# A change to a kernel

A Trainium2 kernel in Tile. Each change is traced through the code before it is run; then its result is given, and at the end why.

## The inputs

From the reference program:

~~~python
D_MODEL = 1024
BATCH = 1
SEQ = 128
DEPTH = 2
DEC_BATCH = 1
DEC_SEQ = 512
PAST_LEN = 128
GRID_W = 64
GROUP_W = D_MODEL // 4
HEAD_DIM = 64
DA_HEADS = GROUP_W // HEAD_DIM
DA_QK = HEAD_DIM // 2
DA_V = HEAD_DIM
MLA_HEADS = GROUP_W // HEAD_DIM
MLA_NOPE = HEAD_DIM
MLA_ROPE = HEAD_DIM // 2
MLA_V = HEAD_DIM
MLA_Q_LORA = GROUP_W
MLA_KV_LORA = GROUP_W // 2
NA_HEADS = GROUP_W // HEAD_DIM
NA_DIM = HEAD_DIM
NA_KR = 8
NA_KC = 16
CONV_CH = GROUP_W
CONV_W = 31
D_FF = 4 * D_MODEL
ROPE_BASE = 10000.0
QBLK = 128
EPS = 1e-6
N_MOD = 6
IN_SIZES = (2 * DA_HEADS * DA_QK, 2 * DA_HEADS * DA_QK, DA_HEADS * DA_V,
            MLA_Q_LORA, MLA_KV_LORA, MLA_ROPE,
            NA_HEADS * NA_DIM, NA_HEADS * NA_DIM, NA_HEADS * NA_DIM,
            2 * CONV_CH)
IN_COLS = sum(IN_SIZES)
IN_OFFSETS = tuple(int(o) for o in np.cumsum(IN_SIZES)[:-1])
MIX_OUT = DA_HEADS * DA_V + MLA_HEADS * MLA_V + NA_HEADS * NA_DIM + CONV_CH
~~~

The reference program's inputs, by name, type and shape:

~~~text
x_prompt: float32 [1, 128, 1024]
x_sample: float32 [1, 512, 1024]
c: float32 [1, 1024]
cache_da_k: float32 [1, 2, 4, 128, 64]
cache_da_v: float32 [1, 2, 4, 128, 64]
cache_mla_ckv: float32 [1, 2, 128, 128]
cache_mla_krope: float32 [1, 2, 128, 32]
cache_na_k: float32 [1, 2, 4, 128, 64]
cache_na_v: float32 [1, 2, 4, 128, 64]
c_ctx: float32 [1024]
w_mod: float32 [2, 1024, 6144]
b_mod: float32 [2, 6144]
g_norm_mix: float32 [2, 1024]
g_norm_ff: float32 [2, 1024]
w_in: float32 [2, 1024, 2464]
da_lambda_q1: float32 [2, 32]
da_lambda_k1: float32 [2, 32]
da_lambda_q2: float32 [2, 32]
da_lambda_k2: float32 [2, 32]
g_da_subln: float32 [2, 64]
g_mla_q: float32 [2, 256]
w_mla_qup: float32 [2, 256, 384]
g_mla_kv: float32 [2, 128]
w_mla_kvup: float32 [2, 128, 512]
na_rpb: float32 [2, 4, 15, 31]
conv_dw: float32 [2, 31, 256]
conv_b: float32 [2, 256]
conv_ln_g: float32 [2, 256]
conv_ln_b: float32 [2, 256]
w_out: float32 [2, 1024, 1024]
w_ff1: float32 [2, 1024, 4096]
w_ff2: float32 [2, 4096, 1024]
g_final: float32 [1024]
~~~

## The kernel

This version passes the check below. Parts that the changes do not touch are left out, as marked.

~~~python
import math
import numpy as np
import concourse.bass as bass
import concourse.tile as tile
from concourse import mybir
F32 = mybir.dt.float32
F32R = mybir.dt.float32r
AF = mybir.ActivationFunctionType
ALU = mybir.AluOpType
AX = mybir.AxisListType
L = 2
T = 640
NLAT = 512
KEYS = 768
EPS = 1e-6
HALF = ((0, 320), (320, 640))
TABLE_LN = "natural_log_exp_and_others"
# ... lines 18 to 20 left out
MLA_SCALE = 96 ** -0.5
# ... lines 22 to 24 left out
SH1, SC1, G1, SH2, SC2, G2 = range(6)
# ... lines 26 to 43 left out
END = object()
PROGRAM = "S0 mx0 | T2 ev2 ex0 sc1 | PV3 oc3 |".split()
class Builder:
    def __init__(self, tc, sb, ps, d):
# ... lines 48 to 50 left out
        self.gb = [ps.tile([128, 512], F32, name=f"g{i}") for i in range(2)]
        self.sb = [ps.tile([128, 1024], F32, name=f"s{i}") for i in range(3)]
        self.pti = self.fi = self.gi = self.si = self.ti = self.ei = self.oi = self.smi = 0
        self.bg, self.credit = [], 0
        self.x = self.F("x", 0, 8, T)
        rope = self.F("rope", 0, 2, 512)
        self.cosT, self.sinT = rope[:, 0], rope[:, 1]
        self.ident = self.F("ident", 0, 128)
        self.ones = self.F("ones", 0, 128)
        self.bones = self.F("bones", 0, 128)
        self.eps = self.F("eps", 0, 1)
        self.mods = self.F("mods", 0, 2, 2, 48)
        self.gs = self.F("gs", 0, 2, 2, 8)
        self.cb = self.F("c", 0, 2, 1024)
        self.acc = self.F("mla", 6144, T)
        self.rn = self.F("mla", 8704, T)
# ... lines 67 to 72 stand in the diff
    def _view(self, arena, at, shape):
        n = int(np.prod(shape))
        v = arena[:, at // 4:at // 4 + n]
# ... lines 76 to 80 left out
    def F(self, name, off, *shape):
        return self._view(self.fa, F_AT[name] + off, shape)
    def R(self, name, off, *shape):
# ... lines 84 to 90 stand in the diff
    def tmp(self, n=320):
        if n <= 320:
            self.ti += 1
            return self.F("tmp", 1280 * (self.ti % 4), n)
        self.ti = (self.ti // 2 + 1) * 2
# ... lines 96 to 101 stand in the diff
        self.smi += 1
        return self.F("sm", 16 * (self.smi % 16), n)
    def col(self, l, c, n=1):
        return self.F("cols", (l * NCOL + c) * 4, n)
    def mod(self, l, v, which):
        return self.mods[:, l, v, which * 8:which * 8 + 8]
    def split(self, hi, lo, src, lo_eng=None):
        nc = self.nc
        nc.scalar.copy(hi, src)
        (lo_eng or nc.gpsimd).tensor_tensor(out=lo, in0=src, in1=hi.bitcast(F32), op=ALU.subtract)
# ... lines 112 to 129 left out
    def w_get(self):
        n = self.w_n
        self.w_n += 1
        return self.w_hl(n)
    def w_done(self):
        self.w_cut()
# ... lines 136 to 140 left out
    def piece(self, ps, w, kt, cols, mv, t0, t1, m=128):
        for k in range(kt):
            self.mm3(ps, (w[0][:, k, cols:cols + m], w[1][:, k, cols:cols + m]),
                     (mv[0][:, k, t0:t1], mv[1][:, k, t0:t1]), k == 0, k == kt - 1)
# ... lines 145 to 150 left out
    def tick(self, ns=0, steps=1):
        for _ in range(steps):
            for ch in list(self.chains):
                if next(ch, END) is END:
                    self.chains.remove(ch)
        self.fill(ns)
    def finish_chains(self):
        while self.chains:
            self.tick()
    def drain(self, left=0):
        while len(self.bg) > left:
            self.bg.pop(0)[1]()
    def mod_load(self, l, j, slot, eng):
# ... lines 164 to 173 stand in the diff
        for v in range(2):
            nc.vector.tensor_tensor(out=self.mod(l, v, which), in0=self.mod(l, v, which),
                                    in1=self.col(l, C_BMOD + which * 8, 8), op=ALU.add)
    def mod_gain(self, l, site):
        nc = self.nc
        which, g = (SC1, C_GMIX) if site == 0 else (SC2, C_GFF)
        for v in range(2):
            nc.vector.scalar_tensor_tensor(out=self.gs[:, site, v], in0=self.mod(l, v, which), scalar=1.0,
                                           in1=self.col(l, g, 8), op0=ALU.add, op1=ALU.mult)
    def sumsq(self, m, h):
        nc = self.nc
        t0, t1 = HALF[h]
        acc = self.acc[:, t0:t1]
        if m == 0:
            nc.scalar.activation(acc, self.x[:, m, t0:t1], AF.Square)
        else:
            sq = self.tmp()
            nc.scalar.activation(sq, self.x[:, m, t0:t1], AF.Square)
            nc.gpsimd.tensor_tensor(out=acc, in0=acc, in1=sq, op=ALU.add)
    def rsq(self, out, src, scale):
        nc = self.nc
        p = src.shape[0]
        nc.scalar.activation(out, src, AF.Ln, bias=self.eps[:p], scale=scale)
        nc.scalar.activation(out, out, AF.Exp, scale=-0.5)
    def spans(self, h):
        t0, t1 = HALF[h]
        if t1 <= NLAT:
            return [(0, t0, t1)]
        return [(0, t0, NLAT), (1, NLAT, t1)]
# ... lines 203 to 209 stand in the diff
        return r
    def norm(self, l, site, h):
        nc = self.nc
        t0, t1 = HALF[h]
        r = self.rms_r(h)
        yield
        sh = SH1 if site == 0 else SH2
        prev = None
        def low(k, t):
            for v, a, b in self.spans(h):
                nc.vector.scalar_tensor_tensor(out=self.hl[:, k, a:b], in0=t[:, a - t0:b - t0],
                                               scalar=self.mod(l, v, sh)[:, k:k + 1],
                                               in1=self.hh[:, k, a:b].bitcast(F32), op0=ALU.add, op1=ALU.subtract)
        for k in range(8):
            t = self.tmp()
            for v, a, b in self.spans(h):
                u = t[:, a - t0:b - t0]
                nc.vector.scalar_tensor_tensor(out=u, in0=self.x[:, k, a:b], scalar=self.gs[:, site, v, k:k + 1],
                                               in1=r[:, a - t0:b - t0], op0=ALU.mult, op1=ALU.mult)
                nc.scalar.activation(self.hh[:, k, a:b], u, AF.Identity, bias=self.mod(l, v, sh)[:, k:k + 1])
            if prev:
                low(*prev)
            prev = (k, t)
            if k < 7:
                yield
        low(*prev)
    def resid(self, l, which, m, h, ps):
        nc = self.nc
        t0, _ = HALF[h]
# ... lines 239 to 264 left out
    def conv_finish(self, l, dst):
# ... lines 266 to 270 left out
        ps = [self.g(), self.g()]
        for b, (u0, u1, _) in enumerate(seq):
# ... lines 273 to 285 left out
        ps = [self.g(), self.g()]
        for b, (u0, u1, t0) in enumerate(seq):
            for c in range(2):
                nc.tensor.matmul(ps[b][:, 0:u1 - u0], self.ones, z[c][:, t0:t0 + u1 - u0], start=c == 0, stop=c == 1)
        for b, (u0, u1, t0) in enumerate(seq):
            self.rsq(r[:, t0:t0 + u1 - u0], ps[b][:, 0:u1 - u0], 1.0 / 256)
        yield
        for c in range(2):
            for u0, u1, t0 in seq:
                nc.vector.tensor_tensor(out=z[c][:, t0:t0 + u1 - u0], in0=y[c][:, u0:u1], in1=r[:, t0:t0 + u1 - u0],
                                        op=ALU.mult)
            nc.vector.tensor_scalar(out=z[c], in0=z[c], scalar1=lnh[:, 0, c:c + 1], scalar2=lnh[:, 1, c:c + 1],
                                    op0=ALU.mult, op1=ALU.add)
            yield
        nc.scalar.preload_act_table_set(TABLE_TANH)
# ... lines 301 to 306 stand in the diff
        yield
        for c in range(2):
            src = z[c][:, 0:512].rearrange("p (r w) -> p w r", r=8)
            hi, lo = (a[:, c, 0:512].rearrange("p (w r) -> p w r", r=8) for a in dst)
# ... lines 311 to 327 stand in the diff
        wv = tuple(a.rearrange("p (k c) -> p k c", c=128) for a in w)
        for h, (t0, t1) in enumerate(HALF):
            ps = self.g()
            self.piece(ps[0:m, 0:320], wv, 8, 0, (self.hh, self.hl), t0, t1, m)
            if h == 1:
                self.w_done()
            evac(h, ps)
            self.tick(3200 - busy)
    def conv_evac(self, l, c, part):
        nc = self.nc
        def evac(h, ps):
# ... lines 339 to 344 left out
            nl = min(t1, NLAT) - t0
# ... lines 346 to 353 left out
    def in_conv(self, l):
        nc = self.nc
        ws = [self.w_get(), self.w_get()]
        wv = [tuple(a.rearrange("p (k c) -> p k c", c=128) for a in w) for w in ws]
        evs = [self.conv_evac(l, 0, "b"), self.conv_evac(l, 0, "a")]
        for h, (t0, t1) in enumerate(HALF):
            for i in range(2):
                ps = self.g()
                self.piece(ps[:, 0:320], wv[i], 8, 0, (self.hh, self.hl), t0, t1)
                if h == 0 and i == 0:
                    for _ in self.norm(l, 0, 1):
                        pass
                    nc.scalar.preload_act_table_set(TABLE_TANH)
                if h == 1:
                    self.w_done()
# ... lines 369 to 371 left out
        nc.scalar.preload_act_table_set(TABLE_LN)
    def v(self, name):
        return self.A(0 if name == "na" else 6144, 6, 256)
    def in_v(self, l, name):
# ... lines 376 to 382 stand in the diff
            for j in range(5):
                for k in range(4):
                    kk = part * 4 + k
                    tk = slice(j * 128, j * 128 + 128)
                    self.mm3(acc[j], (self.hh[:, kk, tk], self.hl[:, kk, tk]), (wv[0][:, k], wv[1][:, k]),
                             kk == 0, kk == 7)
                if part == 1:
                    nc.scalar.copy(v[:, 5 if j == 4 else j], acc[j])
                self.tick(1000)
            self.w_done()
# ... lines 393 to 397 left out
    def na_evac(self, l, p, kind):
        nc = self.nc
        def evac(h, ps):
# ... lines 401 to 405 left out
            nl = min(t1, NLAT) - t0
# ... lines 407 to 411 left out
    def da_evac(self, l, p, kind):
        nc = self.nc
        def evac(h, ps):
            t0, t1 = HALF[h]
            dst = self.qk_q("da", p) if kind == "q" else self.qk_k("da", p)
            nl = min(t1, NLAT) - t0
            if t1 > NLAT:
                c0 = 512 if kind == "q" else 640
                nc.scalar.copy(dst[:, c0:c0 + 128], ps[:, nl:320])
                if kind == "k":
                    nc.sync.dma_start(self.d["dak"][l, :, p], dst[:, 640:768])
            self.rope(dst[:, t0:t0 + nl], ps[:, 0:nl], t0, nl)
# ... lines 424 to 430 stand in the diff
        for s in srcs:
            sq = self.tmp(n)
# ... lines 433 to 447 stand in the diff
        nc.sync.dma_start(ckv[:, 512:640], self.d["cckv"][l])
        nc.sync.dma_start(kr[64:96, 512:640], self.d["ckr"][l])
        def ev_q(i):
            def evac(h, ps):
                t0, t1 = HALF[h]
                nc.scalar.copy(qd[:, i, t0:t1], ps[:, 0:320])
            return evac
        def ev_kv(h, ps):
            t0, t1 = HALF[h]
            nl = min(t1, NLAT) - t0
            nc.scalar.copy(ckv[:, t0:t0 + nl], ps[:, 0:nl])
            if t1 > NLAT:
                nc.scalar.copy(ckv[:, 640:768], ps[:, nl:320])
        def ev_kr(h, ps):
            t0, t1 = HALF[h]
            nl = min(t1, NLAT) - t0
            if t1 > NLAT:
                nc.scalar.copy(kr[64:96, 640:768], ps[64:96, nl:320])
                nc.sync.dma_start(self.d["mkr"][l], kr[64:96, 640:768])
            self.rope(kr[64:96, t0:t0 + nl], ps[64:96, 0:nl], t0, nl, rows=slice(64, 96))
        def lora():
            for t0, t1 in HALF:
                yield from self.lora_norm([qd[:, 0, t0:t1], qd[:, 1, t0:t1]],
                                          [self.col(l, C_GQ), self.col(l, C_GQ + 1)], 1.0 / 256)
                yield
            for t0, t1 in ((0, 256), (256, 512), (640, 768)):
# ... lines 474 to 484 stand in the diff
    def turn_out(self, u):
        self.pti += 1
        n = u["nb"] * 128
        u["pt"] = self.A(12288 + 2560 * (self.pti % 2), n)
        self.nc.scalar.copy(u["pt"], u["t"][:, 0:n])
    def pv(self, u, p, vals):
        u["o"] = self.g()[:, 0:128]
        for b, v in enumerate(vals):
            self.nc.tensor.matmul(u["o"], v[:, p * 128:p * 128 + 128] if v.shape[1] > 128 else v, u["pt"][:, b * 128:b * 128 + 128],
                                  start=b == 0, stop=b == len(vals) - 1)
    def o_copy(self, u, h, i, row):
# ... lines 496 to 520 left out
    def na_unit(self, l, h, i, orow):
        nc = self.nc
        p, r0 = h // 2, 64 * (h % 2)
        rows = slice(r0, r0 + 64)
        q = self.qk_q("na", p)[rows, i * 128:i * 128 + 128]
        k = self.qk_k("na", p)[rows]
        v = self.v("na")
        nk = 128 if i == 4 else 384
        u = {"nb": nk // 128}
        def S():
            sl = self.slot()
            u["s_"], u["t"] = sl[:, 0:nk], sl[:, 512:1024]
            if i == 4:
                nc.tensor.matmul(sl[:, 0:128], q, k[:, 640:768], start=True, stop=True)
                return
            nxt, prv = 128 * min(i + 1, 3), 128 * max(i, 1) - 64
            step = abs(prv - nxt)
            lo = min(nxt, prv)
            pair = k[:, lo:lo + 2 * step].rearrange("p (a b) -> p a b", b=step)[:, ::-1 if prv < nxt else 1, 0:64]
            nc.tensor.matmul(sl[:, 0:128], q, pair, start=True, stop=True)
            nc.tensor.matmul(sl[:, 128:256], q, k[:, i * 128:i * 128 + 128], start=True, stop=True)
            nc.tensor.matmul(sl[:, 256:384], q, k[:, 512:640], start=True, stop=True)
        def mx():
            m = u["m"] = self.small()
            if i == 4:
                nc.vector.tensor_reduce(out=m, in_=u["s_"], axis=AX.X, op=ALU.max, negate=True)
            else:
                kind = (0, 1, 1, 2)[i]
                nc.vector.tensor_tensor_reduce(out=u["s_"], in0=u["s_"], in1=self.na_bias(kind), scale=-1.0,
                                               scalar=3e38, op0=ALU.add, op1=ALU.min, accum_out=m)
                if i != 1 and h < 3:
# ... lines 552 to 559 stand in the diff
            "ev": lambda: self.turn_out(u),
            "PV": lambda: self.pv(u, p, [v[:, 5]] if i == 4 else [self.edge(p)[:, i], v[:, i], v[:, 4]]),
            "oc": lambda: self.o_split(u, h, i),
        }
    def mla_unit(self, l, h, i, orow):
        nc = self.nc
        q = self.mq[0:96, h, i * 128:i * 128 + 128]
        k = self.mk[0:96, h]
        v = self.v("na")
        nk = 128 if i == 4 else T
        u = {"nb": nk // 128}
        def S():
            sl = self.slot()
            u["s_"], u["t"] = sl[:, 0:nk], sl
            if i == 4:
                nc.tensor.matmul(sl[:, 0:128], q, k[:, 640:768], start=True, stop=True)
            else:
                nc.tensor.matmul(sl[:, 0:512], q, k[:, 0:512], start=True, stop=True)
                nc.tensor.matmul(sl[:, 512:640], q, k[:, 512:640], start=True, stop=True)
        def mx():
            m = u["m"] = self.small()
# ... lines 581 to 588 stand in the diff
            "ev": lambda: self.turn_out(u),
            "PV": lambda: self.pv(u, h // 2, [v[:, 5]] if i == 4 else [v[:, j] for j in range(5)]),
            "oc": lambda: self.o_split(u, h, i),
# ... lines 592 to 609 stand in the diff
            for b in range(4):
                to = slice(32 * b, 32 * b + 32)
                nc.sync.dma_start(sq[to], (qh, qh, ql, ql)[b][rows])
                nc.sync.dma_start(sk[to], (kh, kl, kh, kl)[b][rows])
    def da_unit(self, l, h, i, orow):
        nc = self.nc
        v = self.v("da")
        st = [self.stk(2 * (h % 2) + c) for c in range(2)]
        nk = 128 if i == 4 else T
        sq = self.F("sq", 40 * (h // 2 % 2), 5, 2)
        u = {"nb": nk // 128}
        def S():
            sl = [self.slot(), self.slot()]
            u["t"] = self.slot()
            u["s_"] = [a[:, 0:nk] for a in sl]
            for c in range(2):
                q, k = st[c][0][:, i * 128:i * 128 + 128], st[c][1]
                if i == 4:
                    nc.tensor.matmul(sl[c][:, 0:128], q, k[:, 640:768], start=True, stop=True)
                else:
                    nc.tensor.matmul(sl[c][:, 0:512], q, k[:, 0:512], start=True, stop=True)
                    nc.tensor.matmul(sl[c][:, 512:640], q, k[:, 512:640], start=True, stop=True)
        def mx():
            u["m"] = [self.small() for _ in range(2)]
            for c in range(2):
# ... lines 635 to 642 stand in the diff
            s = u["s"]
            r = self.small()
            nc.vector.reciprocal(r, s[:, 1:2])
            nc.vector.scalar_tensor_tensor(out=r, in0=r, scalar=self.F("lam", 4 * l, 1), in1=s[:, 0:1],
                                           op0=ALU.mult, op1=ALU.mult)
            e1, e2 = u["ee"]
            u["e"] = e1
            nc.vector.scalar_tensor_tensor(out=e1, in0=e2, scalar=r, in1=e1, op0=ALU.mult, op1=ALU.add)
            nc.gpsimd.tensor_scalar(out=sq[:, i, h % 2:h % 2 + 1], in0=s[:, 0:1], scalar1=s[:, 0:1], scalar2=64.0 * EPS,
                                    op0=ALU.mult, op1=ALU.mult)
        return {
            "S": S, "mx": mx, "ex": ex, "sc": sc, "T": lambda: self.turn(u),
            "ev": lambda: self.turn_out(u),
# ... lines 656 to 713 stand in the diff
        width = 128 * mt
        def one(wv, m, mm, h):
            t0, t1 = HALF[h]
            ps = self.g()
            for k in range(kt):
                a, b = mv[k // 2]
                self.mm3(ps[:, 0:320], (wv[0][:, k, mm * 128:mm * 128 + 128], wv[1][:, k, mm * 128:mm * 128 + 128]),
                         (a[:, k % 2, t0:t1], b[:, k % 2, t0:t1]), k == 0, k == kt - 1)
            return ps
        def after(m, h, ps):
            self.resid(l, G1, m, h, ps)
            if last:
                self.sumsq(m, h)
        if last:
            ws = [tuple(a.rearrange("p (k c) -> p k c", c=width) for a in self.w_get()) for _ in range(ngran)]
            for h in range(2):
                for gi, wv in enumerate(ws):
                    for mm in range(mt):
                        m = gi * mt + mm
                        ps = one(wv, m, mm, h)
                        if h == 1 and mm == mt - 1:
                            self.w_done()
                        after(m, h, ps)
                        yield
            return
        for gi in range(ngran):
            wv = tuple(a.rearrange("p (k c) -> p k c", c=width) for a in self.w_get())
            for mm in range(mt):
                for h in range(2):
                    m = gi * mt + mm
                    ps = one(wv, m, mm, h)
                    if mm == mt - 1 and h == 1:
# ... lines 746 to 778 stand in the diff
                ps = self.g()
                wc = slice(p * 128, p * 128 + 128)
                self.mm3(ps[:, 0:384], (w[0][:, wc], w[1][:, wc]), (cn[0][:, c0:c0 + 384], cn[1][:, c0:c0 + 384]), True, True)
                nc.scalar.copy(self.mk[0:64, 2 * p, c0:c0 + 384], ps[0:64, 0:384])
                nc.vector.tensor_copy(self.mk[0:64, 2 * p + 1, c0:c0 + 384], ps[64:128, 0:384])
                yield
        v = self.v("na")
        for j in range(6):
            ps = self.g()[:, 0:256]
            tk = slice(j * 128, j * 128 + 128)
            self.mm3(ps, (cn[0][:, tk], cn[1][:, tk]), (w[0][:, 256:512], w[1][:, 256:512]), True, True)
            if j == 5:
# ... lines 791 to 796 stand in the diff
        return self._view(self.hd, 0, (4, T)), self._view(self.hd, 10240, (4, T))
    def ff1_half(self, wv, c, m, h):
        t0, t1 = HALF[h]
        ps = self.g()
        self.piece(ps[:, 0:320], wv, 8, 0, (self.hh, self.hl), t0, t1)
        return ps
    def ff1_after(self, ps, c, m, h):
        nc = self.nc
        hi, lo = self.hid(c)
        t0, t1 = HALF[h]
# ... lines 807 to 812 left out
    def ff1(self, c, m):
        wv = tuple(a.rearrange("p (k c) -> p k c", c=128) for a in self.w_get())
# ... lines 815 to 832 left out
        t0, t1 = HALF[h]
        ps = self.g()
# ... lines 835 to 840 left out
    def ff2(self, l, c, q, last):
        wv = tuple(a.rearrange("p (k c) -> p k c", c=256) for a in self.w_get())
# ... lines 843 to 870 left out
    def silu_c(self):
        nc = self.nc
        half = self.F("mla", 0, 1024)
# ... lines 874 to 878 left out
    def start(self):
# ... lines 880 to 882 left out
        ring = [self.F("conv", 4096 * s, 1024) for s in range(8)]
        js = list(range(8, 16)) + list(range(0, 8))
        engs = [nc.sync, nc.scalar]
        for i in range(8):
            self.mod_load(0, js[i], ring[i], engs[i % 2])
        for l in range(L):
            nc.gpsimd.dma_start(self.F("cols", l * NCOL * 4, NCOL), d["cols"][l])
        for k in range(8):
            nc.gpsimd.dma_start(self.x[:, k], d["xT"][:, k])
# ... lines 892 to 897 stand in the diff
                self.mod_load(0, js[i + 8], ring[i % 8], nc.sync)
        nc.sync.dma_start(self.F("ones", 0, 256), d["cst"][:, 1152:1408])
        for _ in range(3):
            self.w_dma()
        nc.sync.dma_start(self.F("rope", 0, 1152), d["cst"][:, 0:1152])
# ... lines 903 to 923 left out
            nc.vector.tensor_scalar(out=self.F("gda", 4 * l, 1), in0=self.col(l, C_GSUB), scalar1=1.0 - init, scalar2=None,
                                    op0=ALU.mult)
    def mod_jobs(self, l, whichs, ring):
        js = [w * 8 + i for w in whichs for i in range(8)]
        n = len(ring)
        state = {"loaded": 0}
        def load():
            i = state["loaded"]
            if i < len(js):
                self.mod_load(l, js[i], ring[i % n], self.nc.sync)
                state["loaded"] += 1
        def job(i):
            if i == 0:
                for _ in range(n):
                    load()
            self.mod_dot(l, js[i], ring[i % n])
            load()
            if js[i] % 8 == 7:
                self.mod_bias(l, js[i] // 8)
                if js[i] // 8 == SC2:
                    self.mod_gain(l, 1)
        return [(2300, lambda i=i: job(i)) for i in range(len(js))]
    def mix(self, l):
        nc, d = self.nc, self.d
        dwh = self.F("dwh", 0, 62)
        nc.vector.tensor_scalar(out=dwh, in0=self.col(l, C_DW, 62), scalar1=0.5, scalar2=None, op0=ALU.mult)
        nc.vector.tensor_scalar(out=self.F("lnh", 0, 4), in0=self.col(l, C_LNG, 4), scalar1=0.5, scalar2=None, op0=ALU.mult)
        self.conv_zero()
        if l == 0:
            for _ in self.norm(l, 0, 0):
# ... lines 954 to 1011 stand in the diff
        if l == 0:
            self.bg = self.mod_jobs(l, [G2], ring) + self.bg
        for c in range(9):
            if c == 1:
                self.drain(min(later, len(self.bg)))
            for q in range(4):
# ... lines 1018 to 1023 left out
                if (c, q) == (8, 1):
                    self.drain()
                    nc.scalar.preload_act_table_set(TABLE_LN)
                    if l + 1 < L:
                        self.mod_gain(l + 1, 0)
                        chain = self.norm(l + 1, 0, 0)
# ... lines 1030 to 1032 left out
                    else:
                        chain = self.final(0)
# ... lines 1035 to 1037 left out
                        for _ in self.final(1):
                            pass
                    return
    def final(self, h):
        nc = self.nc
        gf = self.F("gfin", 0, 8)
        t0, t1 = HALF[h]
        r = self.rms_r(h)
        yield
        for k in range(8):
            nc.vector.scalar_tensor_tensor(out=self.x[:, k, t0:t1], in0=self.x[:, k, t0:t1], scalar=gf[:, k:k + 1],
# ... lines 1049 to 1066 stand in the diff
            for l in range(L):
                with self.tc.tile_pool(name=f"att{l}", bufs=1) as pool:
                    self.at = pool.tile([128, OVER // 4], F32, name=f"at{l}")
                    self.mix(l)
                with self.tc.tile_pool(name=f"ff{l}", bufs=1) as pool:
                    self.hd = pool.tile([128, OVER // 4], F32R, name=f"hd{l}")
                    self.ff(l)
_INS = {
    "xT": (128, 8, T), "cc": (2, 1024), "wg": (L, NGRAN, 128, 1024), "wmod": (L, 48, 128, 1024), "cols": (L, 128, NCOL),
# ... lines 1076 to 1082 left out
def _constants():
    tok = np.arange(NLAT)
    pos = np.stack([tok % 8, tok // 8]).astype(np.float32)
# ... lines 1086 to 1091 left out
    return np.concatenate([np.tile(cos, (4, 1)), np.tile(sin, (4, 1)), np.eye(128), np.ones((128, 128)), blk],
                          axis=1).astype(np.float32)
# ... lines 1094 to 1110 left out
def _layout(a):
# ... lines 1112 to 1116 left out
    for l in range(L):
# ... lines 1118 to 1120 left out
        def gran(w):
            k, n = w.shape
            g.append(w.reshape(k // 128, 128, n).transpose(1, 0, 2).reshape(128, -1))
# ... lines 1124 to 1139 left out
        mt(off[3], 0)
        mt(off[3], 1)
        mt(off[4], 0)
# ... lines 1143 to 1153 stand in the diff
        f1, f2 = a["w_ff1"][l], a["w_ff2"][l]
        for c in range(9):
            for q in range(4):
                if c < 8:
                    m = c * 4 + q
                    gran(f1[:, m * 128:m * 128 + 128])
                if c > 0:
                    gran(f2[(c - 1) * 512:c * 512, q * 256:q * 256 + 256])
        assert len(g) == NGRAN
        for i, t in enumerate(g):
# ... lines 1164 to 1179 left out
def kernel(**inputs):
# ... lines 1181 to 1191 left out
    with tile.TileContext(nc) as tc:
        with tc.tile_pool(name="sb", bufs=1) as sb, \
                tc.tile_pool(name="ps", bufs=1, space=bass.MemoryType.PSUM) as ps:
# ... lines 1195 to 1205 left out
~~~

## The check

Each version is built for the chip and then run in the instruction-level simulator with its race detector on. The run must end, and the outputs must be finite and agree with the reference within bounds. A version can fail by a data race, a semaphore race, a deadlock, NaN or inf, wrong values, a read of memory that it has not written, or a refusal by the build. The simulator fills memory that was never written with NaN and refuses most reads of bytes that still belong to an earlier tile. Tile gives a tile its slot at its first write; tiles of one tag take their slots in the order in which the code first writes them, while other ready work may be reordered; a deadlock over slots is found when the kernel is built.

## Change 1, to the kernel above

~~~diff
--- before.py
+++ after.py
@@ -67,6 +67,8 @@
         self.hh = self.R("h", 0, 8, T)
         self.hl = self.R("h", 20480, 8, T)
         self.chains = []
+        self.ring = self.gb + self.sb
+        self.junk = None
         self.w_n = 0
         self.w_split = self.w_load = 0
         self.ng = L * NGRAN
@@ -84,7 +86,7 @@
         return self._view(self.ra, R_AT[name] + off, shape)
     def g(self):
         self.gi += 1
-        return self.gb[self.gi % 2]
+        return self.ring[self.gi % len(self.ring)]
     def slot(self):
         self.si += 1
         return self.sb[self.si % 3]
@@ -96,6 +98,9 @@
         t = self.F("tmp", 1280 * (self.ti % 4), n)
         self.ti += 1
         return t
+    def etile(self, n):
+        self.ei += 1
+        return self.F("e", 2560 * (self.ei % 5), n)
     def A(self, off, *shape):
         return self._view(self.at, off, shape)
     def small(self, n=1):
@@ -164,10 +169,9 @@
         eng.dma_start(slot, self.d["wmod"][l, j])
     def mod_dot(self, l, j, slot):
         nc = self.nc
-        junk = self.F("e", 0, 1024)
         for v in range(2):
             nc.vector.tensor_tensor_reduce(
-                out=junk, in0=slot, in1=self.cb[:, v], scale=1.0, scalar=0.0,
+                out=self.junk, in0=slot, in1=self.cb[:, v], scale=1.0, scalar=0.0,
                 op0=ALU.mult, op1=ALU.add, accum_out=self.mods[:, l, v, j:j + 1])
     def mod_bias(self, l, which):
         nc = self.nc
@@ -203,7 +207,7 @@
     def rms_r(self, h):
         nc = self.nc
         t0, t1 = HALF[h]
-        ps = self.slot()[:, 0:320]
+        ps = self.g()[:, 0:320]
         nc.tensor.matmul(ps, self.ones, self.acc[:, t0:t1], start=True, stop=True)
         r = self.rn[:, t0:t1]
         self.rsq(r, ps, 1.0 / 1024)
@@ -301,6 +305,7 @@
         th = [self.conv_y(c)[:, 0:T] for c in range(2)]
         for c in range(2):
             nc.scalar.activation(th[c], z[c], AF.Tanh)
+        nc.scalar.preload_act_table_set(TABLE_LN)
         yield
         for c in range(2):
             nc.vector.scalar_tensor_tensor(out=z[c], in0=th[c], scalar=1.0, in1=z[c], op0=ALU.add, op1=ALU.mult)
@@ -311,17 +316,12 @@
             self.split(hi, lo, src)
             self.split(dst[0][:, c, 512:640], dst[1][:, c, 512:640], z[c][:, 512:640])
             yield
-    def rope(self, dst, src, t0, n, scale=1.0, rows=slice(0, 128)):
+    def rope(self, dst, src, t0, n, rows=slice(0, 128)):
         nc = self.nc
         sh = self.tmp(n)[rows]
         nc.vector.stream_shuffle(sh, src, SHUF)
-        nc.vector.scalar_tensor_tensor(out=dst, in0=src, scalar=scale, in1=self.cosT[rows, t0:t0 + n],
-                                       op0=ALU.mult, op1=ALU.mult)
-        if scale == 1.0:
-            nc.gpsimd.tensor_tensor(out=sh, in0=sh, in1=self.sinT[rows, t0:t0 + n], op=ALU.mult)
-        else:
-            nc.vector.scalar_tensor_tensor(out=sh, in0=sh, scalar=scale, in1=self.sinT[rows, t0:t0 + n],
-                                           op0=ALU.mult, op1=ALU.mult)
+        nc.vector.tensor_tensor(out=dst, in0=src, in1=self.cosT[rows, t0:t0 + n], op=ALU.mult)
+        nc.gpsimd.tensor_tensor(out=sh, in0=sh, in1=self.sinT[rows, t0:t0 + n], op=ALU.mult)
         nc.gpsimd.tensor_tensor(out=dst, in0=dst, in1=sh, op=ALU.add)
     def mtile(self, evac, m=128, busy=500):
         w = self.w_get()
@@ -376,7 +376,7 @@
         nc = self.nc
         v = self.v(name)
         nc.sync.dma_start(v[:, 4], self.d[f"c{name}v"][l])
-        acc = [self.slot()[:, 0:256] for _ in range(3)] + [self.g()[:, 0:256] for _ in range(2)]
+        acc = [self.g()[:, 0:256] for _ in range(5)]
         for part in range(2):
             w = self.w_get()
             wv = tuple(a.rearrange("p (k c) -> p k c", c=256) for a in w)
@@ -424,7 +424,7 @@
         return evac
     def mla_raw(self):
         return self.F("mla", 0, 2, T), self.F("mla", 5120, KEYS), self.F("mla", 8192, KEYS)
-    def lora_norm(self, srcs, gains, scale, after=None):
+    def lora_norm(self, srcs, gains, scale):
         nc = self.nc
         n = srcs[0].shape[1]
         sqs = []
@@ -433,15 +433,13 @@
             nc.scalar.activation(sq, s, AF.Square)
             sqs.append(sq)
         yield
-        ps = self.slot()[:, 0:n]
+        ps = self.g()[:, 0:n]
         for i, sq in enumerate(sqs):
             nc.tensor.matmul(ps, self.ones, sq, start=i == 0, stop=i == len(srcs) - 1)
         r = self.tmp(n)
         self.rsq(r, ps, scale)
         for s, g in zip(srcs, gains):
             nc.vector.scalar_tensor_tensor(out=s, in0=s, scalar=g, in1=r, op0=ALU.mult, op1=ALU.mult)
-        if after:
-            after()
     def in_mla(self, l):
         nc = self.nc
         qd, ckv, kr = self.mla_raw()
@@ -474,11 +472,14 @@
                 yield from self.lora_norm([ckv[:, t0:t1]], [self.col(l, C_GKV)], 1.0 / 128)
                 yield
             nc.sync.dma_start(self.d["mckv"][l], ckv[:, 640:768])
+            self.split(*self.mla_cn(), ckv)
+            yield
+            yield from self.conv_finish(l, (self.R("oa", 0, 2, T), self.R("oa", 5120, 2, T)))
         self.mtile(ev_q(0))
         self.mtile(ev_q(1))
         self.mtile(ev_kv)
-        self.chains.append(lora())
         self.mtile(ev_kr, m=96)
+        return lora()
     def turn(self, u):
         for b in range(u["nb"]):
             self.nc.tensor.transpose(u["t"][:, b * 128:b * 128 + 128], u["e"][:, b * 128:b * 128 + 128], self.ident)
@@ -552,8 +553,7 @@
                     self.na_bias_load(l, h + 1, kind)
         def ex():
             s = u["s"] = self.small()
-            u["e"] = self.F("e", 1536 * (self.ei % 4), nk)
-            self.ei += 1
+            u["e"] = self.F("e", 1536 * ((h * 5 + i) % 4), nk)
             nc.scalar.activation(u["e"], u["s_"], AF.Exp, bias=u["m"], scale=1.0 if i == 4 else -1.0, accum_out=s)
         return {
             "S": S, "mx": mx, "ex": ex, "sc": lambda: self.softmax_row(u), "T": lambda: self.turn(u),
@@ -581,8 +581,7 @@
             nc.vector.tensor_reduce(out=m, in_=u["s_"], axis=AX.X, op=ALU.max, negate=True)
         def ex():
             s = u["s"] = self.small()
-            u["e"] = self.F("e", 2560 * (self.ei % 4), nk)
-            self.ei += 1
+            u["e"] = self.etile(nk)
             nc.scalar.activation(u["e"], u["s_"], AF.Exp, bias=u["m"], accum_out=s)
         return {
             "S": S, "mx": mx, "ex": ex, "sc": lambda: self.softmax_row(u), "T": lambda: self.turn(u),
@@ -592,18 +591,20 @@
         }
     def stk(self, mm):
         return self.R("h", 5632 * mm, T), self.R("h", 5632 * mm + 2560, KEYS)
-    def da_hl(self):
+    def da_hl(self, p):
+        if p == 0:
+            return [self.R("oa", 0, T), self.R("oa", 2560, T), self.R("oa", 5120, KEYS), self.R("ob", 7168, KEYS)]
         return [self.R("h", 22528 + o, n) for o, n in ((0, T), (2560, T), (5120, KEYS), (8192, KEYS))]
     def da_cut(self, p):
         nc = self.nc
-        qh, ql, kh, kl = self.da_hl()
+        qh, ql, kh, kl = self.da_hl(p)
         q, k = self.qk_q("da", p), self.qk_k("da", p)
         nc.scalar.activation(qh, q, AF.Copy, scale=DA_SCALE)
         nc.vector.scalar_tensor_tensor(out=ql, in0=q, scalar=DA_SCALE, in1=qh.bitcast(F32), op0=ALU.mult, op1=ALU.subtract)
         self.split(kh, kl, k)
-    def da_stack(self, par):
-        nc = self.nc
-        qh, ql, kh, kl = (a.bitcast(F32) for a in self.da_hl())
+    def da_stack(self, p, par):
+        nc = self.nc
+        qh, ql, kh, kl = (a.bitcast(F32) for a in self.da_hl(p))
         for mm in (2 * par, 2 * par + 1):
             rows = slice(32 * mm, 32 * mm + 32)
             sq, sk = (a.bitcast(F32) for a in self.stk(mm))
@@ -635,8 +636,7 @@
                 nc.vector.tensor_reduce(out=u["m"][c], in_=u["s_"][c], axis=AX.X, op=ALU.max, negate=True)
         def ex():
             s = u["s"] = self.small(2)
-            u["ee"] = [self.F("e", 2560 * (self.ei % 3), nk), self.F("e", 7680 + 2560 * (self.ei % 2), nk)]
-            self.ei += 1
+            u["ee"] = [self.etile(nk), self.etile(nk)]
             for c in range(2):
                 nc.scalar.activation(u["ee"][c], u["s_"][c], AF.Exp, bias=u["m"][c], accum_out=s[:, c:c + 1])
         def sc():
@@ -656,58 +656,55 @@
             "PV": lambda: self.pv(u, h // 2, [v[:, 5]] if i == 4 else [v[:, j] for j in range(5)]),
             "oc": lambda: self.o_copy(u, h, i, orow),
         }
-    def pipeline(self, l, make, finish, hooks):
-        order = [(h, i) for h in range(4) for i in range(5)]
+    def pipeline(self, l, hooks):
+        self.ei = 2
+        order = [(self.na_unit, h, i) for h in range(4) for i in range(5)]
+        order += [(self.da_unit, h, i) for h in range(4) for i in range(5)]
+        order += [(self.mla_unit, h, i) for i in range(5) for h in range(4)]
+        rows = [self.F("conv", 6144 + 2560 * p, T) for p in range(2)]
         n = len(order)
-        units, rows = [], {}
+        units = []
         depth = max(int(p[-1]) for p in PROGRAM if p != "|")
         for t in range(n + depth):
             if t < n:
-                h, i = order[t]
-                rows[h // 2] = self.F("conv", 6144 + 2560 * (h // 2), T)
+                make, h, i = order[t]
                 units.append(make(l, h, i, rows[h // 2]))
             for p in PROGRAM:
                 if p == "|":
-                    yield
+                    yield t
                     continue
                 stage, x = p[:-1], t - int(p[-1])
                 if not 0 <= x < n:
                     continue
                 units[x][stage]()
-                if stage == "oc" and finish:
-                    h, i = order[x]
-                    if h % 2 == 1 and i == 4:
-                        self.chains.append(finish(h // 2, rows[h // 2]))
+                make, h, i = order[x]
+                if stage == "oc" and make == self.da_unit and h % 2 == 1 and i == 4:
+                    self.chains.append(self.da_finish(l, h // 2, rows[h // 2]))
             if t in hooks:
                 hooks[t]()
-    def da_finish(self, l):
-        nc = self.nc
-        def finish(p, row):
-            o = (self.R("oa", 0, 2, T), self.R("oa", 5120, 2, T))
-            sq = self.F("conv", 0, T)
-            nc.scalar.activation(sq, row, AF.Square)
-            eb = self.F("conv", 2560, T)
-            src = self.F("sq", 40 * (p % 2), 10)
-            nc.gpsimd.tensor_copy(eb.rearrange("p (a b) -> p a b", b=64), src.unsqueeze(2).to_broadcast([128, 10, 64]))
-            yield
-            yield
-            r = sq
-            for t0, t1 in ((0, 512), (512, 640)):
-                ps = self.g()
-                nc.tensor.matmul(ps[:, 0:t1 - t0], self.bones, sq[:, t0:t1], start=True, stop=False)
-                for t in range(t0, t1, 128):
-                    nc.tensor.matmul(ps[:, t - t0:t - t0 + 128], eb[:, t:t + 128], self.ident, start=False, stop=t + 128 == t1)
-                rr = r[:, t0:t1]
-                nc.scalar.activation(rr, ps[:, 0:t1 - t0], AF.Ln, scale=1.0 / 64)
-                nc.scalar.activation(rr, rr, AF.Exp, scale=-0.5)
-            yield
-            nc.vector.scalar_tensor_tensor(out=row, in0=row, scalar=self.F("gda", 4 * l, 1), in1=r,
-                                           op0=ALU.mult, op1=ALU.mult)
-            yield
-            self.split(o[0][:, p], o[1][:, p], row)
-            self.da_done = p
-            yield
-        return finish
+    def da_finish(self, l, p, row):
+        nc = self.nc
+        o = (self.R("oa", 0, 2, T), self.R("oa", 5120, 2, T))
+        sq = self.F("conv", 0, T)
+        nc.scalar.activation(sq, row, AF.Square)
+        eb = self.F("conv", 2560, T)
+        src = self.F("sq", 40 * p, 10)
+        nc.gpsimd.tensor_copy(eb.rearrange("p (a b) -> p a b", b=64), src.unsqueeze(2).to_broadcast([128, 10, 64]))
+        yield
+        yield
+        for t0, t1 in ((0, 512), (512, 640)):
+            ps = self.g()
+            nc.tensor.matmul(ps[:, 0:t1 - t0], self.bones, sq[:, t0:t1], start=True, stop=False)
+            for t in range(t0, t1, 128):
+                nc.tensor.matmul(ps[:, t - t0:t - t0 + 128], eb[:, t:t + 128], self.ident, start=False, stop=t + 128 == t1)
+            r = sq[:, t0:t1]
+            nc.scalar.activation(r, ps[:, 0:t1 - t0], AF.Ln, scale=1.0 / 64)
+            nc.scalar.activation(r, r, AF.Exp, scale=-0.5)
+        yield
+        nc.vector.scalar_tensor_tensor(out=row, in0=row, scalar=self.F("gda", 4 * l, 1), in1=sq,
+                                       op0=ALU.mult, op1=ALU.mult)
+        yield
+        self.split(o[0][:, p], o[1][:, p], row)
     def out_pieces(self, l, regs, ngran, mt, last=False):
         kt = 2 * len(regs)
         mv = [(self.R(r, 0, 2, T), self.R(r, 5120, 2, T)) for r in regs]
@@ -746,33 +743,15 @@
                         self.w_done()
                     after(m, h, ps)
                     yield
-    def mla_up(self, l):
-        nc = self.nc
-        qd, ckv, kr = self.mla_raw()
-        qn = (self.R("ob", 0, 2, T), self.R("ob", 5120, 2, T))
-        cn = (self.R("h", 22528, KEYS), self.R("h", 25600, KEYS))
-        self.mq = self.F("na", 0, 4, T)
+    def mla_cn(self):
+        return self.R("h", 33792, KEYS), self.R("h", 36864, KEYS)
+    def kv_up(self, l):
+        nc = self.nc
+        cn = self.mla_cn()
+        kr = self.mla_raw()[2]
         self.mk = self.F("na", 10240, 4, KEYS)
-        for i in range(2):
-            self.split(qn[0][:, i], qn[1][:, i], qd[:, i])
-        w = self.w_get()
-        wv = tuple(a[:, 0:768].rearrange("p (k c) -> p k c", c=384) for a in w)
-        for h in range(4):
-            for half, (t0, t1) in enumerate(HALF):
-                ps = self.g()
-                self.piece(ps[0:96, 0:320], wv, 2, h * 96, qn, t0, t1, 96)
-                if h == 3 and half == 1:
-                    self.w_done()
-                nl = min(t1, NLAT) - t0
-                nc.scalar.activation(self.mq[0:64, h, t0:t1], ps[0:64, 0:320], AF.Copy, scale=MLA_SCALE)
-                if t1 > NLAT:
-                    nc.scalar.activation(self.mq[64:96, h, NLAT:T], ps[64:96, nl:320], AF.Copy, scale=MLA_SCALE)
-                self.rope(self.mq[64:96, h, t0:t0 + nl], ps[64:96, 0:nl], t0, nl, MLA_SCALE, slice(64, 96))
-                yield
-        self.split(cn[0], cn[1], ckv)
         for h in range(4):
             nc.sync.dma_start(self.mk[64:96, h], kr[64:96])
-        yield
         w = self.w_get()
         for p in range(2):
             for c0 in (0, 384):
@@ -791,6 +770,34 @@
                 self.w_done()
             nc.scalar.copy(v[:, j], ps)
             yield
+    def q_up(self, l):
+        nc = self.nc
+        qd = self.mla_raw()[0]
+        qn = (self.R("ob", 0, 2, T), self.R("ob", 5120, 2, T))
+        self.mq = self.F("na", 0, 4, T)
+        for i in range(2):
+            self.split(qn[0][:, i], qn[1][:, i], qd[:, i])
+        yield
+        w = self.w_get()
+        wv = tuple(a[:, 0:768].rearrange("p (k c) -> p k c", c=384) for a in w)
+        rot = self.tmp(T)
+        for m in (2, 0, 1):
+            for h, (t0, t1) in enumerate(HALF):
+                ps = self.g()
+                self.piece(ps[:, 0:320], wv, 2, m * 128, qn, t0, t1)
+                if m == 1 and h == 1:
+                    self.w_done()
+                if m == 2:
+                    nc.scalar.activation(rot[:, t0:t1], ps[:, 0:320], AF.Copy, scale=MLA_SCALE)
+                else:
+                    nc.scalar.activation(self.mq[0:64, 2 * m, t0:t1], ps[0:64, 0:320], AF.Copy, scale=MLA_SCALE)
+                    nc.vector.tensor_scalar(out=self.mq[0:64, 2 * m + 1, t0:t1], in0=ps[64:128, 0:320], scalar1=MLA_SCALE,
+                                            scalar2=None, op0=ALU.mult)
+                yield
+            if m == 2:
+                self.rope(rot[:, 0:NLAT], rot[:, 0:NLAT], 0, NLAT)
+                for h in range(4):
+                    nc.sync.dma_start(self.mq[64:96, h], rot[32 * h:32 * h + 32])
     def hid(self, c):
         if c % 2:
             return self.R("oa", 0, 4, T), self.R("ob", 0, 4, T)
@@ -892,6 +899,7 @@
         nc.vector.memset(self.eps, EPS)
         self.silu_c()
         nc.scalar.preload_act_table_set(TABLE_LN)
+        self.junk = self.F("e", 0, 1024)
         for i in range(16):
             self.mod_dot(0, js[i], ring[i % 8])
             if i + 8 < 16:
@@ -954,58 +962,68 @@
                 pass
         self.in_conv(l)
         if l == 0:
-            ring = [self.F("da", 4096 * s, 1024) for s in range(4)]
-            jobs = self.mod_jobs(0, [G1, SH2, SC2], ring)
-            self.bg = jobs + self.bg
-            nconv = len(self.bg) - len(jobs)
+            self.junk = self.A(12288, 1024)
+            self.bg = self.mod_jobs(0, [G1, SC2], [self.F("e", 4096 * s, 1024) for s in range(3)]) + self.bg
         self.in_v(l, "na")
         for p in range(2):
             nc.sync.dma_start(self.qk_k("na", p)[:, 512:640], d["cnak"][l, :, p])
             self.mtile(self.na_evac(l, p, "q"))
             self.mtile(self.na_evac(l, p, "k"))
         self.in_v(l, "da")
-        if l == 0:
-            self.drain(nconv)
         for p in range(2):
             nc.sync.dma_start(self.qk_k("da", p)[:, 512:640], d["cdak"][l, :, p])
             self.mtile(self.da_evac(l, p, "q"))
             self.mtile(self.da_evac(l, p, "k"))
-        self.in_mla(l)
+        self.da_cut(0)
+        self.chains.append(self.in_mla(l))
         self.drain()
-        self.finish_chains()
-        oa = (self.R("oa", 0, 2, T), self.R("oa", 5120, 2, T))
         for kind in range(3):
             self.na_bias_load(l, 0, kind)
         self.edge_load(0)
         self.edge_load(1)
-        self.da_cut(0)
-        self.da_stack(0)
-        self.da_stack(1)
-        self.chains.append(self.conv_finish(l, oa))
-        for _ in self.pipeline(l, self.na_unit, None, {}):
-            self.tick()
-        self.finish_chains()
-        def main_da():
-            yield from self.out_pieces(l, ["oa", "ob"], 4, 2)
-            yield from self.mla_up(l)
-        side = self.pipeline(l, self.da_unit, self.da_finish(l), {
-            1: lambda: self.da_cut(1), 7: lambda: self.da_stack(0), 12: lambda: self.da_stack(1)})
-        self.weave(main_da(), 35, side, 69)
-        self.finish_chains()
-        side = self.pipeline(l, self.mla_unit, None, {})
-        self.weave(self.out_pieces(l, ["oa"], 2, 4), 16, side, 69)
-        self.finish_chains()
-        chain = None
-        for i, _ in enumerate(self.out_pieces(l, ["ob"], 2, 4, last=True)):
-            if i == 8:
-                chain = self.norm(l, 1, 0)
-            if chain is not None:
-                next(chain, None)
-                next(chain, None)
-        for _ in chain:
+        self.da_stack(0, 0)
+        self.da_stack(0, 1)
+        self.ring = self.gb
+        last = self.out_pieces(l, ["ob"], 2, 4, last=True)
+        def main():
+            for _ in range(8):
+                next(last)
+                yield
+        plan = [(23, 26, self.kv_up(l), 10), (26, 33, self.out_pieces(l, ["oa", "ob"], 4, 2), 16), (33, 39, self.q_up(l), 7),
+                (44, 54, self.out_pieces(l, ["oa"], 2, 4), 16), (55, 63, main(), 8)]
+        hooks = {4: lambda: self.da_cut(1), 28: lambda: self.da_stack(1, 0), 33: lambda: self.da_stack(1, 1)}
+        if l == 0:
+            def mods():
+                self.junk = self.F("mla", 0, 1024)
+                self.bg = self.mod_jobs(0, [SH2], [self.F("conv", 4096 * s, 1024) for s in range(2)])
+            hooks[46] = mods
+        done, pos = 0, 0
+        for t in self.pipeline(l, hooks):
+            pos = pos + 1 if plan and t >= plan[0][0] else 0
+            if pos:
+                t0, t1, gen, n = plan[0]
+                if pos == 1 and t0 == 44:
+                    self.finish_chains()
+                while done < n and done * (t1 - t0) * 3 < pos * n:
+                    next(gen)
+                    done += 1
+                if done == n:
+                    for _ in gen:
+                        pass
+                    plan.pop(0)
+                    done = pos = 0
+            self.tick(1200)
+        self.drain()
+        norm = self.norm(l, 1, 0)
+        for _ in last:
+            next(norm, None)
+            next(norm, None)
+        for _ in norm:
             pass
+        self.ring = self.gb + self.sb
     def ff(self, l):
         nc = self.nc
+        self.junk = self.F("e", 0, 1024)
         ring = [self.F("conv", 4096 * i, 1024) for i in range(5)]
         self.bg = self.mod_jobs(l + 1, range(6), ring) if l + 1 < L else []
         later = len(self.bg)
@@ -1049,18 +1067,6 @@
                                            in1=r, op0=ALU.mult, op1=ALU.mult)
             (nc.sync if k % 2 else nc.scalar).dma_start(self.d["y"][:, k, t0:t1], self.x[:, k, t0:t1])
             yield
-    def weave(self, main, nmain, side, nside):
-        a = b = 0
-        while main or side:
-            if main and (not side or a * nside <= b * nmain):
-                if next(main, END) is END:
-                    main = None
-                a += 1
-            else:
-                if next(side, END) is END:
-                    side = None
-                b += 1
-            self.tick()
     def run(self):
         with self.tc.manual_schedule():
             self.start()
@@ -1143,11 +1149,11 @@
         gran(np.tile(win[:, off[5]:off[5] + 32], (1, 4)))
         wo = a["w_out"][l]
         cn = np.concatenate([wo[768:1024], wo[512:768]], axis=0)
+        gran(a["w_mla_kvup"][l].reshape(128, 4, 2, 64).transpose(0, 2, 1, 3).reshape(128, 512))
         for q in range(4):
             gran(cn[:, q * 256:q * 256 + 256])
-        gran(a["w_mla_qup"][l])
-        up = a["w_mla_kvup"][l].reshape(128, 4, 2, 64).transpose(0, 2, 1, 3).reshape(128, 512)
-        gran(up)
+        qup = a["w_mla_qup"][l].reshape(256, 4, 96)
+        gran(np.concatenate([qup[:, :, 0:64].reshape(256, 256), qup[:, :, 64:96].reshape(256, 128)], axis=1))
         for base in (0, 256):
             for q in range(2):
                 gran(wo[base:base + 256, q * 512:q * 512 + 512])
~~~

### Trace

**Step 1. The hunks in order.**
- `__init__`, `g()`: PSUM ring `self.ring = self.gb + self.sb` (five tiles); `slot()` still rotates the three `sb` tiles.
- `etile`: five 2560-byte places in "e". `mod_dot` writes `self.junk`.
- `rms_r`, `in_v`, `lora_norm`: PSUM now from `g()`.
- `conv_finish`: a table preload. `rope`: no scale.
- `in_mla`: the lora chain also splits ckv into `mla_cn` and runs `conv_finish`, and is returned.
- na `ex`: "e" by unit number; mla and da `ex`: `etile`.
- `da_hl(p)`, `da_stack(p, par)`: pair 0 in "oa"/"ob", pair 1 in "h".
- `pipeline`: one stream of 60 units (na, da, mla). `da_finish` becomes a generator method.
- `kv_up` and `q_up` replace `mla_up`; the granule layout changes.
- `mix`: a plan and hooks; `weave` goes.

**Step 2. "e" bytes.** `self.ei % 5` ends at 4·2560+2560 = 12800, the same end as the old 7680+2560+2560. The mod ring takes 3·4096 = 12288. With `self.ei = 2`, unit 20 gets places 3 and 4 (7680 to 12800). Unit 18 sits at 3072 to 4608 (18 % 4 = 2) and unit 19 starts at 4608. Unit 21 takes places 0 and 1 (0 to 5120) in `ex0` at t=21. Unit 19 is read by `T2` at t=21, which PROGRAM lists ahead of `ex0`, and unit 18 was read at t=20. Closed.

**Step 3. "h".** `stk(3)` ends at 3·5632+2560+3072 = 22528. `da_hl(1)` runs 22528 to 33792, and `mla_cn` 33792 to 39936, below 40960. All mtiles that read `hh`/`hl` are issued before the returned chain is first stepped. Disjoint.

**Step 4. Does `conv_finish` overwrite `da_hl(0)` in "oa" before it is copied?** `self.chains.append(self.in_mla(l))` only stores the generator. `drain` pops `bg`, not chains. `da_stack(0, 0)` and `da_stack(0, 1)` come before the first pipeline `tick`. The copies are issued first, and the dependency tracking on the tile orders the later writes.

**Step 5. Stacks.** Da h=0 is units 20–24 (stk 0, 1), h=1 is 25–29 (stk 2, 3), h=2 is 30–34, h=3 is 35–39. The hook at 28 rewrites stk 0, 1 after S(24) and before S(30). The hook at 33 rewrites stk 2, 3 after S(29) and before S(35). The counts fit.

**Step 6. Granules.** Consumers run kv_up (1), oa/ob (4), q_up (1), oa (2), ob (2). The layout pushes kvup, four of `cn`, qup, then two and two. The qup columns are 256 nope, then 128 rope; m=2 reads columns 256 to 384 and `rot[32 * h:...]` selects head h. They agree.

**Step 7. Overlays by time.** `v("na")` is rewritten by kv_up, which starts at t=23; the last na PV is unit 19 at t=22. `mk` covers the end of "na" from t=23 on, and `mq` the rest once q_up runs from t=33, both past S(19). `da_finish` for pair 1 starts at t=42 and is finished at t=44, before the mod ring takes "conv" at 46. Where the na biases and edges lie is left out.

**Step 8. PSUM slots inside each kind.** Per t the order is `S0 mx0 | T2 ev2 ex0 sc1 | PV3 oc3 |`. A na unit takes one slot, with scores in `sl[:, 0:nk]` and transposes in `sl[:, 512:1024]`. Unit t meets its slot again at t+3, after its T at t+2. A da unit takes three slots: two for scores and one for transposes, always the same three. S(t+1) follows ex(t). Both hold while alone.

**Step 9. What happens where na meets da?** Name unit 17's slot X. With the rotation of three, unit 18 has X+1 and unit 19 has X+2. Unit 20 calls `sl = [self.slot(), self.slot()]` and then `u["t"] = self.slot()`. It gets X and X+1 for scores and X+2 for transposes. This does not depend on the starting value of `si`. Score slot 1 of unit 20 is therefore unit 18's slot.

**Step 10. The order at t=20.**
- `S0`: unit 20 (da h=0, i=0) writes `sl[1][:, 0:512]`, then `sl[1][:, 512:640]`, in X+1.
- `mx0`: the maximum over 640 columns is taken.
- `T2`: unit 18 is h=3, i=3, so nk=384 and nb=3. Its `u["t"]` is X+1's columns 512 to 1024. The three transposes write 512 to 896.
- `ev2`: unit 18 copies its own transposes out correctly.
- `ex0`: unit 20 runs Exp on `u["s_"][1]`, columns 0 to 640 of X+1.

Columns 512 to 640 now hold unit 18's transposed softmax values rather than unit 20's scores against the cached keys. Is another copy of those scores kept? None: `u["s_"] = [a[:, 0:nk] for a in sl]` is the PSUM itself.

**Step 11. Is it ordered, and finite?** `manual_schedule` is in force, and by the printed order the transposes follow the score matmul and precede Exp. Tracked dependencies enforce just that order, so no race is reported. A transpose overwrites, so the columns hold ordinary softmax values. Exp of these minus the maximum is finite for ordinary scores. The sum `s[:, 1]` and `e2` are both wrong for 128 queries, over 128 of 640 keys. This occurs in both layers, since `pipeline` runs in each `mix`. The old code ran each kind in its own pipeline with its tail flushed, so no na T could fall between a da S and ex.

**Step 12. The next meetings.** At t=21, T(19) writes X+2, the transpose slot, whose next user is T(20) at t=22, after ev(19). From da to mla, unit 40 takes X, 41 takes X+1, and T(38) and T(39) stay in X+2; S(42) takes X+2 at t=42, after ev(39) at 41. These are clean.

**Step 13. Operands.** The q_up `tensor_scalar` reads one PSUM tensor and writes SBUF, and `rope` on `rot` has SBUF operands on both VectorE and GpSimd. The Trainium skill's PSUM page bars GpSimd only from PSUM, and none is given to it here. No refusal is visible.

**Step 14. Forecast.** The one fault is at the na-to-da seam: unit 18's transposes destroy a quarter-slot of unit 20's second score map before its Exp. It is certain on every schedule, ordered and finite. It should show as first-block errors in differential-attention head 0, hence wrong outputs.

Verdict before the run: it gives wrong values (chance of passing: 5 in 100).

### Result

The version produced NaN or inf.

~~~text
NonfiniteError: fa_61 has 1 nonfinite elements, 0.78125%
~~~

## Trying a fix

Step 10 found it. `fa_61` reports one element in 128, the shape of a `[128, 1]` statistic. Likely one query had its maximum in the overwritten columns, every Exp underflowed, `s[:, 1:2]` became 0, and `nc.vector.reciprocal(r, s[:, 1:2])` gave inf.

~~~diff
--- before.py
+++ after.py
@@ -531,5 +531,5 @@
         def S():
             sl = self.slot()
-            u["s_"], u["t"] = sl[:, 0:nk], sl[:, 512:1024]
+            u["s_"], u["t"] = sl[:, 0:nk], sl[:, 640:1024]
             if i == 4:
                 nc.tensor.matmul(sl[:, 0:128], q, k[:, 640:768], start=True, stop=True)
~~~

A na unit transposes at most three blocks, 384 columns, so 640 to 1024 holds them exactly, and da scores end at 640. T(18) can no longer touch unit 20's scores. Both now share a bank, but all these matmuls are single groups, so cleared written-bits lose no sum, and tracked dependencies order the engines. A wrong value hidden behind the inf, in left-out code, remains the main risk. Chance of passing: 85 in 100.

The patched version passed the check.

The pass confirms that moving the na transposes to 640 to 1024 cures the fault. Whether the nonfinite element arose by underflow, as the try says is likely, or by overflow in a row with a very negative maximum was not shown. The patch gives up no part of the change and adds no stage order; transposes and the second score map's tail still share a bank. The patched version was not run on a chip.

## Why change 1 failed

The rule that decides the case is slot reuse under the printed stage order: between a newer unit's `S` and its `ex`, no older unit's `T` may write the columns of the newer unit's scores. It comes from the kernel's code. Before the change each kind had its own pipeline, whose tail ended before the next kind began. The overwrite follows program order, so a chip would corrupt the same scores (not run).

The trace in hindsight. Steps 9 and 10 reach the true overlap, and step 14 forecast wrong values where the check met a nonfinite one. Step 11 went wrong: "Exp of these minus the maximum is finite for ordinary scores". It assumed score sizes that nothing printed bounds, and followed only the exponentials, not what divides by their sum.

`mx` precedes `T2` in PROGRAM, so the subtracted maximum may belong to an erased column. The guarantee that each row contains an `Exp` of 0, hence a sum of at least 1, is gone, and `nc.vector.reciprocal(r, s[:, 1:2])` in `sc` has no lower bound under it. That weakness could be read before the run; whether a row reached it depends on the data.

Step 14 calls the lost part "a quarter-slot"; 128 of 1024 columns is an eighth.

To carry over. When separate pipelines are joined over a shared PSUM rotation, check each seam for an older unit's scratch columns inside a newer unit's live scores. If scores change between the row maximum and `Exp`, follow the sum into its reciprocal before calling the result finite.
